# A change to a kernel

A Trainium2 kernel in Tile. Each change is traced through the code before it is run; then its result is given, and at the end why.

## The inputs

From the reference program:

~~~python
D_MODEL = 1024
BATCH = 1
SEQ = 256
DEPTH = 2
N_EVEN = (DEPTH + 1) // 2
N_ODD = DEPTH // 2
EPS = 1e-6
CONF_WIDTH = D_MODEL // 2
CONF_KERNEL = 31
LRU_WIDTH = D_MODEL // 2
LRU_HEADS = 8
LRU_HEAD_DIM = LRU_WIDTH // LRU_HEADS
LRU_CONV = 4
LRU_C = 8.0
AB_IN = 2 * CONF_WIDTH + 2 * LRU_WIDTH
AB_OUT = CONF_WIDTH + LRU_WIDTH
ML_HEADS = 8
ML_V_DIM = D_MODEL
ML_HEAD_V = ML_V_DIM // ML_HEADS
ML_HEAD_QK = ML_HEAD_V // 2
ML_QK_DIM = ML_HEADS * ML_HEAD_QK
ML_CHUNK = 64
ML_IN = 2 * ML_QK_DIM + 2 * ML_V_DIM + 2 * ML_HEADS
D_FF = int(math.ceil(8 * D_MODEL / 3 / 256)) * 256
GRID_W = 64
CTX_LEN = 256
N_Q_HEADS = 8
N_KV_HEADS = 2
GQA_GROUP = N_Q_HEADS // N_KV_HEADS
HEAD_DIM = 64
WINDOW = 128
ATT_BLOCK = 128
ROPE_BASE = 10000.0
Q_DIM = N_Q_HEADS * HEAD_DIM
KV_DIM = N_KV_HEADS * HEAD_DIM
SG_GROUPS = 8
SG_HEAD = 64
SG_WIDTH = SG_GROUPS * SG_HEAD
SG_CHUNK = 128
EVEN_IN = Q_DIM + 2 * KV_DIM + 2 * SG_WIDTH
EVEN_MIX = Q_DIM + SG_WIDTH
CONV_WIDTH = D_MODEL
def setup_inputs(seed=0):
    out = dict(first_inputs(seed))
    for name, value in second_inputs(seed + 1).items():
        if name != "x":
            out[name + "_2"] = value
    return out
def setup_inputs(seed=0):
    import zlib
    import numpy as np
    out = dict(_drawn_inputs(seed))
    spreads = {}
    factors = {'lru_b_a': 8.0,
     'lru_b_x': 8.0,
     'ctx_2': 6.314,
     'c_ctx_2': 2.826,
     'b_ada_2': 2.928,
     'g_norm2_2': 3.016,
     'attn_sink_2': 8.0,
     'g_sgu_2': 6.092,
     'b_spatial_2': 6.629,
     'b_router_group_2': 8.0,
     'b_router_expert_2': 8.0}
    for name, (base, spread) in spreads.items():
        noise = np.random.default_rng([zlib.crc32(name.encode()), seed]).standard_normal(out[name].shape)
        drawn = base * np.exp(spread * noise) if base else spread * noise
        out[name] = __import__('jax').numpy.asarray(drawn.astype(out[name].dtype))
    for name, factor in factors.items():
        out[name] = (out[name] * factor).astype(out[name].dtype)
    return out
~~~

## The kernel

This version passes the check below. Parts that the changes do not touch are left out, as marked.

~~~python
from contextlib import ExitStack, contextmanager
import numpy as np
import concourse.bass as bass
import concourse.tile as tile
from concourse import mybir
from concourse._compat import with_exitstack
from concourse.bass import ds
F32 = mybir.dt.float32
F32R = mybir.dt.float32r
U32 = mybir.dt.uint32
AF = mybir.ActivationFunctionType
ALU = mybir.AluOpType
AX = mybir.AxisListType
PSUM = bass.MemoryType.PSUM
S = 256
D = 1024
DFF = 2816
EPS = 1e-6
NEXP = 32
# ... lines 20 to 26 stand in the diff
LAST = 3
def chunks(w):
    f = w.shape[1]
    a = w.reshape(8, 128, f // 128, 128).transpose(2, 1, 0, 3)
    return [a[i].reshape(128, 1024) for i in range(f // 128)]
def krows(w):
    return [w[i * 128:(i + 1) * 128] for i in range(w.shape[0] // 128)]
def halves(w):
    r = []
    for h in range(2):
        for i in range(0, w.shape[0], 256):
            a = w[i:i + 256, 512 * h:512 * h + 512]
            r.append(a.reshape(2, 128, 512).transpose(1, 0, 2).reshape(128, 1024))
    return r
# ... lines 41 to 52 left out
for _name, _w in [
    ("ident", 128), ("mlmask", 256), ("ma", 128), ("mb", 128), ("rc", 256), ("rs", 256), ("perm", 128),
# ... lines 55 to 61 left out
def consts():
    f = np.float32
    c = np.zeros((128, NCST), f)
# ... lines 65 to 78 left out
    ang = np.concatenate([ar, ar, ac, ac], axis=1).T
    put("rc", np.tile(np.cos(ang.astype(np.float64)), (2, 1)))
    put("rs", np.tile(np.sin(ang.astype(np.float64)), (2, 1)))
    p = np.zeros((128, 128), f)
# ... lines 83 to 91 left out
def host_layout(inp):
# ... lines 93 to 95 left out
    st = []
    w = g["ab_w_in"][0]
    ch = chunks(w)
    st += [ch[j] for p in range(4) for j in (4 + p, p)]
    st += [ch[j] for p in range(4) for j in (12 + p, 8 + p)]
    kr = krows(g["ab_w_out"][0])
    st += kr[4:] + kr[:4]
    def ffn(l):
        a, b, c = chunks(g["ffn_w_gate"][l]), chunks(g["ffn_w_up"][l]), krows(g["ffn_w_down"][l])
        r = []
        for i in range(0, 22, 2):
            r += a[i:i + 2] + b[i:i + 2]
            if i:
                r += c[i - 2:i]
# ... lines 110 to 122 stand in the diff
    w = chunks(g["w_in_odd_2"][0])
    st += [w[j] for p in range(8) for j in (8 + p, 16 + p, p)]
# ... lines 125 to 132 stand in the diff
    def put(name, v):
        o, w = PCOLS[name]
        pc[:, o:o + w] = v
    def col(v):
        return np.asarray(v).reshape(-1, 128).T
    put("g_mix", col(g["pre_mix_g"]))
    put("g_ffn", col(g["pre_ffn_g"]))
    put("ab_b", col(g["ab_b_in"]))
    put("cconv_b", col(g["conf_conv_b"]))
# ... lines 142 to 147 left out
    put("lconv_w", g["lru_conv_w"][0].reshape(4, 4, 128).transpose(2, 1, 0).reshape(128, 16))
    put("cconv_w", g["conf_conv_w"][0].reshape(31, 4, 128).transpose(2, 1, 0).reshape(128, 124))
    put("ml_qkb", col(g["ml_b_in"][0, :1024]))
    gb = np.zeros((128, 1), f)
    gb[0:8, 0] = g["ml_b_in"][0, 3072:3080]
    gb[32:40, 0] = g["ml_b_in"][0, 3080:3088]
    put("ml_gb", gb)
    put("g_n1", col(g["g_norm1_2"]))
    put("g_n2", col(g["g_norm2_2"]))
    put("oconv_w", g["conv_w_2"][0].reshape(3, 8, 128).transpose(2, 1, 0).reshape(128, 24))
    put("bada", col(g["b_ada_2"]))
    put("bsp", g["b_spatial_2"][0].T)
    rb = np.zeros((128, 2), f)
# ... lines 161 to 166 left out
    br = np.zeros((11, 1024), f)
# ... lines 168 to 172 left out
    br[7] = g["g_final_2"]
    br[9], br[10] = g["c_2"][0], g["c_ctx_2"]
    br[8, :512] = g["g_sgu_2"][0]
    out["brow"] = br
    def bd(w):
        r = np.zeros((128, 4, 128), f)
        for h in range(8):
            o = 64 * (h % 2)
# ... lines 181 to 191 stand in the diff
    out["cst"] = consts()
    out["x"] = np.ascontiguousarray(g["x"][0])
    out["ctxt"] = np.ascontiguousarray(g["ctx_2"][0])
    out["wg"] = np.ascontiguousarray(g["w_gate_2"])
    out["wu"] = np.ascontiguousarray(g["w_up_2"])
    out["wd"] = np.ascontiguousarray(g["w_down_2"])
    return out
class K:
    def __init__(self, ctx, tc, A, out):
        self.ctx, self.tc, self.A, self.out = ctx, tc, A, out
        nc = self.nc = tc.nc
        self.const = ctx.enter_context(tc.tile_pool(name="const", bufs=1))
        self.sm = ctx.enter_context(tc.tile_pool(name="sm", bufs=4))
        self.brp = ctx.enter_context(tc.tile_pool(name="brp", bufs=2))
        self.wk = ctx.enter_context(tc.tile_pool(name="wk", bufs=2))
        self.taps = {}
        c = self.const
        self.x = c.tile([128, 2, D], F32, name="x")
        for t in range(2):
            nc.sync.dma_start(self.x[:, t], A["x"][128 * t:128 * t + 128])
        self.pc = c.tile([128, NPC], F32, name="pc")
        nc.scalar.dma_start(self.pc, A["pcol"])
        self.cst = c.tile([128, NCST], F32, name="cst")
        nc.scalar.dma_start(self.cst, A["cst"])
# ... lines 216 to 218 left out
        self.n_w = 0
# ... lines 220 to 223 left out
    def splitting(self):
        with self.tc.tile_pool(name="sp", bufs=SPB) as self.sp:
            yield
    @contextmanager
    def banks(self, **n):
        with ExitStack() as es:
            for name, k in n.items():
                setattr(self, name, es.enter_context(self.tc.tile_pool(name=name, bufs=k, space=PSUM)))
            yield
# ... lines 233 to 238 left out
    def slot(self):
# ... lines 240 to 242 left out
        for pool, b in self.rings:
            if i < b:
                return pool.tile([128, WT], F32, name="w")
# ... lines 246 to 252 left out
    def brow(self, name, n=D):
        t = self.brp.tile([128, D], F32, name="brow")
        i = BROW[name]
        self.nc.scalar.dma_start(t[:, :n], self.A["brow"][i:i + 1, :n].to_broadcast([128, n]))
        return t
    def next_w(self):
        i = self.n_w
        self.n_w += 1
        if i % 2 == 0:
            self.cur_w = self.slot()
            self.nc.sync.dma_start(self.cur_w, self.A["wst"][i // 2])
        return self.split(self.cur_w[:, (i % 2) * 1024:(i % 2) * 1024 + 1024])
    def split(self, w):
        n = w.shape[-1]
        hi = self.sp.tile([128, n], F32R, name="hi")
        lo = self.sp.tile([128, n], F32R, name="lo")
        self.nc.scalar.activation(hi, w, AF.Copy)
        self.nc.vector.tensor_sub(lo, w, hi.bitcast(F32))
        return hi, lo
    def split_to(self, hi, lo, v, eng=None):
        if eng == "v":
            self.nc.vector.tensor_copy(hi, v)
        else:
            self.nc.scalar.activation(hi, v, AF.Copy)
        self.nc.vector.tensor_sub(lo, v, hi.bitcast(F32))
    def mm(self, *a, **k):
        self.nc.tensor.matmul(*a, **k)
    def bank(self):
        return self.ps.tile([128, 512], F32, name="ps")
    def ws(self, xT, w=None, bank=None):
        hi, lo = w or self.next_w()
        hi = hi.rearrange("p (k f) -> p k f", k=8)
        lo = lo.rearrange("p (k f) -> p k f", k=8)
        o = (bank or self.bank)()[:, :S]
        xh, xl = xT
        for k in range(8):
            self.mm(o, hi[:, k], xh[:, k], start=(k == 0), stop=False)
            self.mm(o, hi[:, k], xl[:, k], start=False, stop=False)
            self.mm(o, lo[:, k], xh[:, k], start=False, stop=(k == 7))
        return o
    def acc4(self):
        return [[self.pa.tile([128, 512], F32, name="pa") for _ in range(2)] for _ in range(2)]
    def ts(self, acc, yh, yl, first, last):
        hi, lo = self.next_w()
# ... lines 297 to 301 left out
    def acc2(self):
        return [self.pa.tile([128, 512], F32, name="pa") for _ in range(2)]
    def half(self, xT):
        acc = self.acc2()
        for kp in range(4):
            hi, lo = self.next_w()
# ... lines 308 to 316 left out
    def ts_last(self, acc, ys, finish, first=False):
        ws = [self.next_w() for _ in ys]
# ... lines 319 to 327 left out
    def rstd(self, ss, n, w=1):
        nc = self.nc
        ms = self.sm.tile([128, 16], F32, name="ms")
        nc.vector.tensor_scalar(ms[:, :w], ss, 1.0 / n, EPS, op0=ALU.mult, op1=ALU.add)
        rs = self.sm.tile([128, 16], F32, name="rs")
        nc.gpsimd.tensor_tensor(rs[:, :w], ms[:, :w], self.mhalf[:, :w], op=ALU.pow)
        return rs[:, :w]
    def sumsq(self, v):
        j = self.wk.tile([128, D], mybir.dt.bfloat16, name="junk1", bufs=1)
        ss = self.sm.tile([128, 2], F32, name="ss")
        self.nc.scalar.activation(j[:, :v.shape[-1]], v, AF.Square, accum_out=ss[:, 0:1])
        return ss[:, 0:1]
    def meansq(self, hs, ss=None):
        if ss is None:
            ss = self.sm.tile([128, 2], F32, name="ss")
# ... lines 343 to 348 left out
    def rstd2(self, ss):
# ... lines 350 to 352 left out
        rs = self.sm.tile([128, 1], F32, name="rs2")
# ... lines 354 to 357 left out
    def norm_T(self, x, gcol, shcol=None, pool=None, xn=None, banks=None, ss=None):
        nc = self.nc
        hi = pool.tile([128, 8, S], F32R, name="xTh")
        lo = pool.tile([128, 8, S], F32R, name="xTl")
        if xn is None:
            xn = self.wk.tile([128, 2, D], F32, name="xn", bufs=1)
        banks = banks or [self.bank() for _ in range(4)]
        for t in range(2):
            rs = self.rstd2(ss[t] if ss else self.meansq(self.xhalf(x, t)))
            nc.vector.tensor_scalar(xn[:, t], x[:, t], rs, None, op0=ALU.mult)
            for k in range(8):
                o = 256 * (k % 2) + 128 * t
                nc.tensor.transpose(banks[k // 2][:, o:o + 128], xn[:, t, k * 128:k * 128 + 128], self.ident)
        for k in range(8):
            p = banks[k // 2][:, 256 * (k % 2):256 * (k % 2) + 256]
            if shcol is None:
                nc.scalar.activation(hi[:, k], p, AF.Copy, scale=gcol(k))
                nc.vector.scalar_tensor_tensor(lo[:, k], p, gcol(k), hi[:, k].bitcast(F32),
                                               op0=ALU.mult, op1=ALU.subtract)
            else:
                v = self.wk.tile([128, S], F32, name="hm")
                nc.scalar.activation(v, p, AF.Identity, scale=gcol(k), bias=shcol(k))
                self.split_to(hi[:, k], lo[:, k], v, "v")
        return hi, lo
    def post(self, acc, g):
        nc = self.nc
        self.xss = [None, None]
        def finish(t):
            ss = self.meansq(acc[t])
# ... lines 387 to 389 left out
            rs = self.rstd2(ss)
            self.add_x(t, tmp, rs)
        return finish
    def add_x(self, t, tmp, rs=None):
        nc = self.nc
        ss = self.sm.tile([128, 2], F32, name="xss")
# ... lines 396 to 407 left out
def phase_ab(self):
    nc, tc = self.nc, self.tc
    with ExitStack() as es:
        es.enter_context(self.banks(ps=4, pa=4))
        p = es.enter_context(tc.tile_pool(name="ab", bufs=1))
        w2 = es.enter_context(tc.tile_pool(name="ab2", bufs=2))
# ... lines 414 to 429 left out
        xT = self.norm_T(self.x, lambda k: self.pcol("g_mix", k), pool=p)
        y = p.tile([128, 4, S + 32], F32, name="yconf")
        nc.vector.memset(y[:, :, 0:32], 0.0)
        for c in range(4):
            pg = self.ws(xT)
# ... lines 435 to 441 left out
        for c in range(4):
            pr = self.ws(xT)
            nc.scalar.activation(rec[:, c, 4:], pr, AF.Identity, bias=self.pcol("ab_b", 12 + c))
            pg = self.ws(xT)
# ... lines 446 to 456 left out
                ps = self.ps.tile([128, 512], F32, name="ps")
# ... lines 458 to 483 left out
        for c in range(4 - PECONV, 4):
            ps = self.bank()
            for k in range(31):
# ... lines 487 to 489 left out
                self.mm(ps[:, :S], dg, y[:, c, 2 + k:2 + k + S], start=(k == 0), stop=(k == 30))
            nc.scalar.activation(z[:, c], ps[:, :S], AF.Identity, bias=self.pcol("cconv_b", c))
        ob = ones.to_broadcast([128, 128])
        ps = self.ps.tile([128, 512], F32, name="ps")
        for c in range(4):
            self.mm(ps[:, :S], ob, z[:, c], start=(c == 0), stop=(c == 3))
# ... lines 496 to 498 left out
        sq = y[:, :, 32:]
        nc.scalar.activation(sq, z, AF.Square)
        ps = self.ps.tile([128, 512], F32, name="ps")
        for c in range(4):
            self.mm(ps[:, :S], ob, sq[:, c], start=(c == 0), stop=(c == 3))
        vr = w2.tile([128, S], F32, name="vr", bufs=1)
        nc.vector.tensor_scalar(vr, ps[:, :S], EPS, None, op0=ALU.add)
        sd = w2.tile([128, S], F32, name="sd", bufs=1)
        nc.scalar.activation(sd, vr, AF.Sqrt)
        nc.vector.reciprocal(sd, sd)
        nc.vector.tensor_mul(mu, sd, sd)
        nc.vector.scalar_tensor_tensor(mu, vr, -0.5, mu, op0=ALU.mult, op1=ALU.mult)
        nc.vector.scalar_tensor_tensor(sd, mu, 1.5, sd, op0=ALU.add, op1=ALU.mult)
        nc.vector.tensor_mul(z, z, sd[:, None, :].to_broadcast([128, 4, S]))
        for c in range(4):
            nc.scalar.activation(z[:, c], z[:, c], AF.Silu, scale=self.pcol("cln_g", c), bias=self.pcol("cln_b", c))
            self.split_to(yh[:, c], yl[:, c], z[:, c])
# ... lines 516 to 521 left out
def log1p(self, out, z, tmp):
    nc = self.nc
    s, q = tmp
    nc.vector.tensor_scalar(q, z, 2.0, None, op0=ALU.add)
    nc.vector.reciprocal(q, q)
    nc.vector.tensor_mul(s, z, q)
    nc.vector.tensor_mul(q, s, s)
    nc.vector.tensor_scalar(out, q, 2.0 / 17, 2.0 / 15, op0=ALU.mult, op1=ALU.add)
    for c in (13, 11, 9, 7, 5, 3, 1):
        nc.vector.tensor_mul(out, out, q)
        nc.vector.tensor_scalar(out, out, 2.0 / c, None, op0=ALU.add)
# ... lines 533 to 535 left out
def phase_ffn(self, l, tiles):
    nc, tc = self.nc, self.tc
    with ExitStack() as es:
        es.enter_context(self.banks(ps=4, pa=4))
        p = es.enter_context(tc.tile_pool(name="ffn", bufs=1))
        w2 = es.enter_context(tc.tile_pool(name="ffn2", bufs=3))
        gpost = self.brow(f"post_ffn{l}")
        self.ada(es.enter_context(tc.tile_pool(name="adap", bufs=1)), tiles)
        xT = self.norm_T(self.x, lambda k: self.pcol("g_ffn", 8 * l + k), pool=p, ss=self.xss)
        acc = self.acc4()
        NC = DFF // 128
        def gate_up(c):
            g, u = self.ws2(xT, 2), None
            u = self.ws2(xT, 2)
            r = []
            for i in range(2):
# ... lines 552 to 557 left out
                self.split_to(yh, yl, y)
                r.append((yh, yl))
# ... lines 560 to 569 left out
        for i in range(4 - LAST):
            self.ts(acc, *before[1][i], False, False) if i < 2 else None
        ys = (before[1] + prev[1])[4 - LAST:]
        self.ts_last(acc, ys, self.post(acc, gpost))
    self.tap(f"ffn{l}", self.x.rearrange("p t d -> p (t d)"))
def ws2(self, xT, n):
    return [self.ws(xT) for _ in range(n)]
K.phase_ffn = phase_ffn
K.ws2 = ws2
# ... lines 579 to 596 stand in the diff
        nc.scalar.activation(ig, pg[0:8], AF.Identity, bias=self.pc[0:8, o_:o_ + 1])
# ... lines 598 to 604 stand in the diff
        o2, _ = PCOLS["ml_qkb"]
        for c in range(4):
            ps = self.ws(xT)
            for j in range(2):
                r = slice(64 * j, 64 * j + 64)
                nc.scalar.activation(kz[r, 2 * c + j], ps[r], AF.Identity, bias=self.pc[r, o2 + 4 + c:o2 + 5 + c])
# ... lines 611 to 617 stand in the diff
        nc.vector.tensor_tensor_scan(B, one.to_broadcast([8, S]), lf, 0.0, op0=ALU.mult, op1=ALU.add)
        g = gb[0:8]
        nc.vector.tensor_sub(g, ig, B)
# ... lines 621 to 627 stand in the diff
        for t in range(2):
            nc.tensor.transpose(ps[:, 64 * t:64 * t + 64], gb[:, 128 * t:128 * t + 128], self.ident[0:64, 0:64])
        nc.vector.tensor_copy(gn, ps[:, :128].rearrange("p (t c) -> p t c", t=2))
        en = p.tile([128, 2, 8], F32, name="en")
        nc.scalar.activation(en, gn[:, :, 32:40], AF.Exp, scale=-1.0)
        v = p.tile([128, 2, 8, 129], F32, name="v")
        nc.vector.memset(v[:, :, :, 128:129], 1.0)
        for hf in range(2):
            acc = self.half(xT)
            for t in range(2):
                nc.vector.tensor_add(v[:, t, 4 * hf:4 * hf + 4, 0:128],
# ... lines 639 to 644 stand in the diff
            self.mm(pq[:, 0:256], kz[:, h, 0:128], q[:, h // 2], start=True, stop=True)
            self.mm(pq[:, 256:384], kz[:, h, 128:256], q[:, h // 2, 128:256], start=True, stop=True)
            pm = self.bank()
            self.mm(pm[:, :S], self.ident[:, h:h + 1].to_broadcast([128, 128]), nM, start=True, stop=True)
            e = w2.tile([128, 384], F32, name="e")
            nc.vector.scalar_tensor_tensor(e[:, 0:256], pm[:, 0:256], gn[:, 0, h:h + 1], mask,
                                           op0=ALU.add, op1=ALU.min)
            nc.vector.scalar_tensor_tensor(e[:, 256:384], pm[:, 128:256], gn[:, 1, h:h + 1], mask[:, 0:128],
# ... lines 653 to 679 stand in the diff
        for hf in range(2):
            acc = self.half(xT)
# ... lines 682 to 689 stand in the diff
            ps = self.bank()
            for t in range(2):
                g = go[:, t, 128 * h:128 * h + 128]
                nc.vector.scalar_tensor_tensor(g, nd[:, t, h, 0:128], f[:, t, h:h + 1], g, op0=ALU.mult, op1=ALU.mult)
                nc.tensor.transpose(ps[:, 128 * t:128 * t + 128], g, self.ident)
            nc.scalar.activation(yh[:, h], ps[:, :S], AF.Copy)
            nc.vector.tensor_sub(yl[:, h], ps[:, :S], yh[:, h].bitcast(F32))
# ... lines 697 to 702 stand in the diff
    for k in range(yh.shape[1]):
        ps = self.ps.tile([128, 512], F32, name="ps")
        for t in range(2):
            nc.tensor.transpose(ps[:, t * 128:t * 128 + 128], v[:, t, k * 128:k * 128 + 128], self.ident)
        nc.scalar.activation(yh[:, k], ps[:, :S], AF.Copy)
        nc.vector.tensor_sub(yl[:, k], ps[:, :S], yh[:, k].bitcast(F32))
K.phase_ml = phase_ml
K.nat_T = nat_T
SEC = {"sh1": 0, "sc1": 1, "g1": 2, "sh2": 3, "sc2": 4, "g2": 5}
def ada_setup(self):
    c = self.const
    self.adac = c.tile([128, 2, 48], F32, name="adac")
    self.adax = c.tile([128, 16], F32, name="adax")
def ada(self, p, tiles):
    nc = self.nc
    cb = p.tile([128, 2, D], F32, name="cb")
    for j, n in ((0, "c"), (1, "cctx")):
        i = BROW[n]
        nc.scalar.dma_start(cb[:, j], self.A["brow"][i:i + 1].to_broadcast([128, D]))
    nc.scalar.activation(cb, cb, AF.Silu)
    o = PCOLS["bada"][0]
    with self.background():
        for i in tiles:
            w = p.tile([128, 2, D], F32, name="wa", bufs=3)
            nc.sync.dma_start(w, self.A["wada"][i].rearrange("p (a k) -> p a k", a=2))
            l, i = divmod(2 * i, 48)
            junk = p.tile([128, D], mybir.dt.bfloat16, name="aj")
            for j, d in ((0, self.adac[:, l]), (1, self.adax)):
                if j == 0 or (l == 0 and i < 16):
                    for a in range(2):
                        nc.vector.scalar_tensor_tensor(junk, w[:, a], 1.0, cb[:, j], op0=ALU.mult, op1=ALU.mult,
                                                       accum_out=d[:, i + a:i + a + 1])
                    nc.vector.tensor_add(d[:, i:i + 2], d[:, i:i + 2], self.pc[:, o + 48 * l + i:o + 48 * l + i + 2])
def adacol(self, l, name):
    o = 8 * SEC[name]
    return self.adac[:, l, o:o + 8]
def gain(self, gname, l, sc):
    o, _ = PCOLS[gname]
    G = self.sm.tile([128, 8], F32, name="G", bufs=2)
    self.nc.vector.scalar_tensor_tensor(G, sc, 1.0, self.pc[:, o + 8 * l:o + 8 * l + 8], op0=ALU.add, op1=ALU.mult)
    return G
def bcast_cols(self, col, dst):
    for h in range(2):
        ps = self.ps.tile([128, 512], F32, name="ps")
        for k in range(4):
            j = 4 * h + k
# ... lines 749 to 757 stand in the diff
    else:
        t = ps
# ... lines 760 to 769 stand in the diff
def ctx_setup(self, pool):
    nc = self.nc
# ... lines 772 to 794 stand in the diff
        po = outer.enter_context(tc.tile_pool(name="evo", bufs=1))
        yh = po.tile([128, 8, S], F32R, name="yh")
        yl = po.tile([128, 8, S], F32R, name="yl")
        with ExitStack() as es:
            es.enter_context(self.banks(ps=4, tp=1, pv=1, pa=2))
            p = es.enter_context(tc.tile_pool(name="ev", bufs=1))
            w2 = es.enter_context(tc.tile_pool(name="ev2", bufs=2))
            self.even_body(p, w2, yh, yl)
        tail()
        with self.banks(ps=4, pa=4):
            g1 = self.brp.tile([128, D], F32, name="brow")
            self.bcast_cols(self.adacol(0, "g1"), g1)
# ... lines 807 to 810 left out
            self.ts_last(acc, [(yh[:, k], yl[:, k]) for k in order[8 - LAST:]], self.gated_add(acc, g1))
    self.tap("mix0", self.x.rearrange("p t d -> p (t d)"))
def even_body(self, p, w2, yh, yl):
    nc = self.nc
    wsp = p.tile([128, 8, 128], F32, name="wsp")
    nc.scalar.dma_start(wsp, self.A["wsp"].rearrange("p (h i) -> p h i", h=8))
    gsgu = self.brow("g_sgu", 512)
    nsink = p.tile([128, 8], F32, name="nsink")
    o, _ = PCOLS["sink"]
    nc.vector.tensor_scalar(nsink, self.pc[:, o:o + 8], -1.0, None, op0=ALU.mult)
# ... lines 821 to 827 stand in the diff
    for t in range(2):
        mc, mk = (slice(384, 512), self.cs("ma")) if t == 0 else (slice(256, 384), self.cs("mb"))
        for c in range(4):
            self.attend(qr[:, c, 128 * t:128 * t + 128], c, mc, mk, nsink, w2,
                        yh[:, c, 128 * t:128 * t + 128], yl[:, c, 128 * t:128 * t + 128])
    ug = p.tile([128, 2, 512], F32, name="ug")
    z = p.tile([128, 2, 512], F32, name="z")
    acc = self.half(xT)
    for t in range(2):
        s = self.sm.tile([128, 4], F32, name="sgs")
        nc.scalar.activation(z[:, t], acc[t], AF.Gelu, accum_out=s[:, 0:1])
        nc.vector.tensor_scalar(s[:, 1:2], s[:, 0:1], 1.0 / 512, None, op0=ALU.mult)
        nc.vector.tensor_scalar(z[:, t], z[:, t], s[:, 1:2], None, op0=ALU.subtract)
        rs = self.rstd(self.sumsq(z[:, t]), 512)
        nc.vector.scalar_tensor_tensor(z[:, t], z[:, t], rs, gsgu[:, :512], op0=ALU.mult, op1=ALU.mult)
    acc = self.half(xT)
# ... lines 844 to 846 left out
    for hh in range(2):
        ps = self.bank()
        for i in range(4):
            h = 4 * hh + i
            self.mm(ps[:, 128 * i:128 * i + 128], wsp[:, h], z[:, :, 64 * h:64 * h + 64], start=True, stop=True)
        for i in range(4):
            h = 4 * hh + i
            u = ug[:, :, 64 * h:64 * h + 64]
            nc.vector.scalar_tensor_tensor(u, ps[:, 128 * i:128 * i + 128].rearrange("p (t c) -> p t c", t=2),
                                           self.pc[:, o + h:o + h + 1], u, op0=ALU.add, op1=ALU.mult)
    self.nat_T(ug, yh[:, 4:8], yl[:, 4:8])
def attend(self, q, c, mc, mk, nsink, w2, oh, ol):
    nc = self.nc
    st = self.sm.tile([128, 6, 2], F32, name="ast")
    P = w2.tile([128, 2, 512], F32, name="P")
    ns = nsink[:, c:8:4]
    for g in range(2):
        ps = self.bank()
        self.mm(ps, q, self.kc[:, g], start=True, stop=False)
        self.mm(ps[:, mc], self.ident, mk, start=False, stop=True)
        nc.vector.tensor_reduce(st[:, 0, g:g + 1], ps, axis=AX.X, op=ALU.max, negate=True)
        nc.vector.tensor_scalar(st[:, 1, g:g + 1], st[:, 0, g:g + 1], 0.125, ns[:, g:g + 1],
                                op0=ALU.mult, op1=ALU.min)
        nc.scalar.activation(P[:, g], ps, AF.Exp, scale=0.125, bias=st[:, 1, g:g + 1],
                             accum_out=st[:, 2, g:g + 1])
    nc.vector.tensor_sub(st[:, 3], st[:, 1], ns)
    nc.scalar.activation(st[:, 3], st[:, 3], AF.Exp)
    nc.vector.tensor_add(st[:, 4], st[:, 2], st[:, 3])
    nc.vector.reciprocal(st[:, 5], st[:, 4])
    for g in range(2):
        nc.vector.tensor_scalar(P[:, g], P[:, g], st[:, 5, g:g + 1], None, op0=ALU.mult)
    PT = w2.tile([128, 2, 4, 128], F32, name="PT")
    for g in range(2):
        pt = self.tp.tile([128, 512], F32, name="tp")
        for kb in range(4):
            nc.tensor.transpose(pt[:, 128 * kb:128 * kb + 128], P[:, g, 128 * kb:128 * kb + 128], self.ident)
        if g:
            nc.vector.tensor_copy(PT[:, g], pt.rearrange("p (k q) -> p k q", k=4))
        else:
            nc.scalar.activation(PT[:, g], pt.rearrange("p (k q) -> p k q", k=4), AF.Copy)
    po = self.pv.tile([128, 512], F32, name="pv")
    for kb in range(4):
        for g in range(2):
            r = slice(64 * g, 64 * g + 64)
            self.mm(po[r, 0:128], self.vc[:, kb, r], PT[:, g, kb], start=(kb == 0), stop=(kb == 3),
                    tile_position=(0, 64 * g))
    nc.scalar.activation(oh, po[:, 0:128], AF.Copy)
    nc.vector.tensor_sub(ol, po[:, 0:128], oh.bitcast(F32))
def gated_add(self, acc, g):
    nc = self.nc
    self.xss = [None, None]
    def finish(t):
        tmp = self.wk.tile([128, 2, 512], F32, name="ptmp")
# ... lines 900 to 903 left out
def rope(self, ps, out, pool):
    nc = self.nc
    t = pool.tile([128, S], F32, name="rt")
    nc.scalar.activation(t, ps, AF.Copy)
    pp = self.ps.tile([128, 512], F32, name="ps")
    self.mm(pp[:, :S], self.cs("perm"), t, start=True, stop=True)
    u = pool.tile([128, S], F32, name="ru")
    nc.vector.tensor_mul(u, pp[:, :S], self.cs("rs"))
    nc.vector.tensor_mul(out, t, self.cs("rc"))
    nc.vector.tensor_add(out, out, u)
def phase_odd(self):
    nc, tc = self.nc, self.tc
    with ExitStack() as es:
        es.enter_context(self.banks(ps=4, pa=4))
        p = es.enter_context(tc.tile_pool(name="od", bufs=1))
        w2 = es.enter_context(tc.tile_pool(name="od2", bufs=2))
        G1 = self.gain("g_n1", 1, self.adacol(1, "sc1"))
        sh = self.adacol(1, "sh1")
        xT = self.norm_T(self.x, lambda k: G1[:, k:k + 1], lambda k: sh[:, k:k + 1], pool=p)
# ... lines 923 to 927 left out
        for c in range(8):
            cg = self.ws(xT)
            t = w2.tile([128, S], F32, name="cg")
            nc.scalar.activation(t, cg, AF.Copy)
            xt = self.ws(xT)
# ... lines 933 to 935 left out
            for k in (1, 2):
                nc.vector.scalar_tensor_tensor(v, y[:, c, k:k + S], self.pcol("oconv_w", 3 * c + k), v,
                                               op0=ALU.mult, op1=ALU.add)
            bg = self.ws(xT)
            nc.vector.tensor_mul(v, bg, v)
            self.split_to(yh[:, c], yl[:, c], v)
        g1 = self.brp.tile([128, D], F32, name="brow")
        self.bcast_cols(self.adacol(1, "g1"), g1)
        acc = self.acc4()
        for k in range(8 - LAST):
# ... lines 946 to 952 stand in the diff
    nc = self.nc
    G2 = self.gain("g_n2", l, self.adacol(l, "sc2"))
    sh = self.adacol(l, "sh2")
    wr = p.tile([128, 8, 36], F32, name="wr")
    nc.scalar.dma_start(wr, self.A["wr"][l].rearrange("p (k e) -> p k e", k=8))
    xn = p.tile([128, 2, D], F32, name="XT", bufs=2)
    xh = p.tile([128, 2, D], F32R, name="xnh")
    xl = p.tile([128, 2, D], F32R, name="xnl")
    h2 = p.tile([128, 8, S], F32, name="XT", bufs=2)
    for t in range(2):
        rs = self.rstd2(self.xss[t])
        nc.vector.tensor_scalar(xn[:, t], self.x[:, t], rs, None, op0=ALU.mult)
    for k in range(8):
        ps = self.ps.tile([128, 512], F32, name="ps")
        for t in range(2):
            nc.tensor.transpose(ps[:, t * 128:t * 128 + 128], xn[:, t, k * 128:k * 128 + 128], self.ident)
        nc.scalar.activation(h2[:, k], ps[:, :S], AF.Identity, scale=G2[:, k:k + 1], bias=sh[:, k:k + 1])
    pl = self.ps.tile([128, 512], F32, name="ps")
    for k in range(8):
        self.mm(pl[0:36, :S], wr[:, k], h2[:, k], start=(k == 0), stop=(k == 7))
    for t in range(2):
        self.split_to(xh[:, t], xl[:, t], xn[:, t])
# ... lines 975 to 977 left out
    pt = self.ps.tile([128, 512], F32, name="ps")
    for t in range(2):
        nc.tensor.transpose(pt[:, 64 * t:64 * t + 36], lt[:, 128 * t:128 * t + 128], self.ident[0:36, 0:36])
    L = p.tile([128, 2, 36], F32, name="L")
    nc.vector.tensor_copy(L, pt[:, :128].rearrange("p (t e) -> p t e", t=2)[:, :, 0:36])
    gl, el = L[:, :, 0:4], L[:, :, 4:36]
    iota = self.cs("iota")
    sm = p.tile([128, 16, 2], F32, name="rsm")
# ... lines 986 to 990 left out
    gm, gs, gi, v0, v1, d, w0, w1 = (sm[:, i] for i in range(8))
    nc.vector.tensor_reduce(gm, gl, axis=AX.X, op=ALU.max)
    nc.vector.tensor_sub(q4[:, 0], gl, b4(gm))
    nc.scalar.activation(q4[:, 1], q4[:, 0], AF.Exp)
    nc.vector.tensor_reduce(gs, q4[:, 1], axis=AX.X, op=ALU.add)
    nc.vector.tensor_scalar(q4[:, 2], q4[:, 0], 0.0, -64.0, op0=ALU.is_equal, op1=ALU.mult)
    nc.vector.tensor_tensor(q4[:, 2], q4[:, 2], iota[:, None, 0:4].to_broadcast([128, 2, 4]), op=ALU.add)
    nc.vector.tensor_reduce(gi, q4[:, 2], axis=AX.X, op=ALU.min)
    nc.vector.tensor_tensor(q4[:, 3], q4[:, 2], b4(gi), op=ALU.is_equal)
    nc.vector.tensor_scalar(q4[:, 3], q4[:, 3], 1e30, -1e30, op0=ALU.mult, op1=ALU.add)
# ... lines 1001 to 1012 left out
    nc.vector.tensor_scalar(w0, d, 1.0, None, op0=ALU.add)
    nc.vector.tensor_mul(w0, w0, gs)
    nc.vector.reciprocal(w0, w0)
    nc.vector.tensor_mul(w1, w0, d)
    A = p.tile([128, 2, 32], F32, name="As")
# ... lines 1018 to 1020 left out
    nc.vector.tensor_tensor(A, i32, b32(tf[:, :, 0]), op=ALU.is_equal)
    nc.vector.tensor_tensor(A1, i32, b32(tf[:, :, 1]), op=ALU.is_equal)
    nc.vector.tensor_mul(W, A, b32(w0))
    nc.vector.tensor_add(A, A, A1)
# ... lines 1025 to 1030 left out
    pp = [self.ps.tile([128, 512], F32, name="ps") for _ in range(2)]
    self.mm(pp[0][:, 0:32], tri, A[:, 0], start=True, stop=True)
    self.mm(pp[1][:, 0:32], one.to_broadcast([128, 128]), A[:, 0], start=True, stop=False)
    self.mm(pp[1][:, 0:32], tri, A[:, 1], start=False, stop=True)
    for t in range(2):
        nc.vector.scalar_tensor_tensor(pos[:, t], pp[t][:, 0:32], 1.0, A[:, t], op0=ALU.add, op1=ALU.mult)
    nc.vector.tensor_scalar(pos, pos, -1.0, None, op0=ALU.add)
    mx = w2.tile([128, 1], F32, name="mx")
    nc.vector.tensor_reduce(mx, pos, axis=AX.XY, op=ALU.max)
    pm = self.ps.tile([128, 512], F32, name="ps")
    nc.tensor.transpose(pm[0:1, 0:128], mx, self.ident)
    m1 = w2.tile([1, 1], F32, name="m1")
    nc.vector.tensor_reduce(m1, pm[0:1, 0:128], axis=AX.X, op=ALU.max)
# ... lines 1044 to 1046 left out
def overflow(self, l, p, w2, g2, h2, pos, W, fl):
    nc, tc = self.nc, self.tc
    flag = nc.values_load(fl, min_val=0, max_val=1, skip_runtime_bounds_check_because="a comparison's result")
    with tc.If(flag):
# ... lines 1051 to 1056 left out
        with tc.For_i(0, NEXP, 1) as e:
            wc = w2.tile([128, 2], F32, name="wc")
# ... lines 1059 to 1062 left out
                ps = [self.ps.tile([128, 512], F32, name="ps") for _ in range(2)]
# ... lines 1064 to 1073 left out
            for t in range(2):
# ... lines 1075 to 1077 left out
                pt = self.ps.tile([128, 512], F32, name="ps")
# ... lines 1079 to 1118 left out
def phase_moe(self, l):
    nc, tc = self.nc, self.tc
    with ExitStack() as es:
        es.enter_context(self.banks(ps=4, pa=4))
        p = es.enter_context(tc.tile_pool(name="moe", bufs=1))
        w2 = es.enter_context(tc.tile_pool(name="moe2", bufs=2))
        g2 = self.brp.tile([128, D], F32, name="brow")
# ... lines 1126 to 1130 left out
        for g in range(NEXP // GE):
# ... lines 1132 to 1140 left out
            XT = p.tile([128, 8, GE * SLOT], F32, name="XT", bufs=2)
            for k in range(8):
                ps = self.ps.tile([128, 512], F32, name="ps")
                o = ps[:, :GE * SLOT]
                for t in range(2):
                    r = P[:, t].rearrange("p a b -> p (a b)")
                    self.mm(o, xh[:, t, 128 * k:128 * k + 128], r, start=(t == 0), stop=False)
                    self.mm(o, xl[:, t, 128 * k:128 * k + 128], r, start=False, stop=(t == 1))
                nc.scalar.activation(XT[:, k], o, AF.Identity, scale=G2[:, k:k + 1], bias=sh[:, k:k + 1])
            ys, pts = [], []
            for pr in range(GE // 2):
                es_ = (e0 + 2 * pr, e0 + 2 * pr + 1)
                gu = []
                for _ in range(2):
                    wt = self.expert_pair(l)
                    ps = self.ps.tile([128, 512], F32, name="ps")
                    for k in range(8):
                        for j in range(2):
                            s0 = SLOT * (2 * pr + j)
                            self.mm(ps[64 * j:64 * j + 64], XT[:, k, s0:s0 + SLOT],
                                    wt[j][k // 4][:, 512 * (k % 4):512 * (k % 4) + 512],
                                    start=(k == 0), stop=(k == 7), tile_position=(0, 64 * j))
                    gu.append(ps)
# ... lines 1164 to 1166 left out
                pt = self.ps.tile([128, 512], F32, name="ps")
                for k in range(4):
                    nc.tensor.transpose(pt[:, 128 * k:128 * k + 128], hid[:, 128 * k:128 * k + 128], self.ident)
                hT = w2.tile([128, 4, 128], F32, name="hT")
                nc.scalar.activation(hT, pt.rearrange("p (k s) -> p k s", k=4), AF.Copy)
                wt = self.expert_pair(l)
                py = [self.pa.tile([128, 512], F32, name="pa") for _ in range(2)]
                for k in range(4):
                    for h in range(2):
                        for j in range(2):
                            o = 1024 * (k % 2) + 512 * h
                            self.mm(py[h][64 * j:64 * j + 64], hT[:, k, 64 * j:64 * j + 64],
                                    wt[j][k // 2][:, o:o + 512],
                                    start=(k == 0), stop=(k == 3), tile_position=(0, 64 * j))
                y = w2.tile([128, D], F32, name="y")
                nc.vector.tensor_copy(y[:, 0:512], py[0])
                nc.scalar.activation(y[:, 512:], py[1], AF.Copy)
                ys.append(y)
                pt = self.ps.tile([128, 512], F32, name="ps")
                for t in range(2):
                    nc.tensor.transpose(pt[:, 128 * t:128 * t + 128],
                                        Pw[:, t, 2 * pr:2 * pr + 2].rearrange("p a b -> p (a b)"), self.ident)
                PT = w2.tile([128, 2, 128], F32, name="PTm")
                nc.scalar.activation(PT, pt[:, :S].rearrange("p (t s) -> p t s", t=2), AF.Copy)
                pts.append(PT)
            for t in range(2):
                for h in range(2):
                    c = slice(512 * h, 512 * h + 512)
                    po = self.pa.tile([128, 512], F32, name="pa")
                    for i in range(GE // 2):
                        self.mm(po, pts[i][:, t], ys[i][:, c], start=(i == 0), stop=(i == GE // 2 - 1))
                    tmp = self.wk.tile([128, 512], F32, name="ptmp")
# ... lines 1199 to 1201 left out
def final(self):
    nc = self.nc
    g = self.brow("g_final")
    for t in range(2):
        rs = self.rstd(self.sumsq(self.x[:, t]), D)
        o = self.wk.tile([128, D], F32, name="xn", bufs=1)
        nc.vector.scalar_tensor_tensor(o, self.x[:, t], rs, g, op0=ALU.mult, op1=ALU.mult)
        nc.sync.dma_start(self.out[128 * t:128 * t + 128], o)
for _f in (load_expert, prefetch, expert_pair, route, overflow, phase_moe, final):
    setattr(K, _f.__name__, _f)
@with_exitstack
def kernel_body(ctx: ExitStack, tc: tile.TileContext, A, out: bass.AP):
    k = K(ctx, tc, A, out)
    k.ada_setup()
    with ExitStack() as right:
        with k.splitting(), tc.tile_pool(name="kvp", bufs=1) as kvp, tc.tile_pool(name="ring1", bufs=R1) as ring1:
            k.rings = [(ring1, R1)]
            k.ctx_setup(kvp)
# ... lines 1220 to 1227 stand in the diff
                k.n_load = 0
                old, k.rings, k.n_ring = (k.rings, k.n_ring), k.rings2, 0
                k.prefetch(0, R2A)
                k.rings, k.n_ring = old
            k.phase_even(tail)
        k.rings2.append((right.enter_context(tc.tile_pool(name="ring2b", bufs=R2B, side="right")), R2B))
        k.rings, k.n_ring = k.rings2, R2A
        k.prefetch(0, R2B)
        k.phase_moe(0)
        with k.splitting():
            k.phase_odd()
# ... lines 1239 to 1241 left out
        with k.banks(ps=1):
            k.final()
_OUT = ((1, S, D), "float32")
def kernel(**inputs):
# ... lines 1246 to 1248 left out
    arrays, A = {}, {}
    for name, a in host_layout(inputs).items():
        arrays[f"in_{name}_dram"] = a
        A[name] = nc.dram_tensor(f"in_{name}_dram", a.shape, mybir.dt.from_np(a.dtype), kind="ExternalInput").ap()
    out = nc.dram_tensor("out_0_dram", _OUT[0], mybir.dt.from_np(np.dtype(_OUT[1])), kind="ExternalOutput").ap()
    with tile.TileContext(nc) as tc:
        kernel_body(tc, A, out[0])
    r = _run(nc, [arrays], core_ids=[0])
    return r.results[0]["out_0_dram"]
~~~

## The check

Each version is built for the chip and then run in the instruction-level simulator with its race detector on. The run must end, and the outputs must be finite and agree with the reference within bounds. A version can fail by a data race, a semaphore race, a deadlock, NaN or inf, wrong values, a read of memory that it has not written, or a refusal by the build. The simulator fills memory that was never written with NaN and refuses most reads of bytes that still belong to an earlier tile. Tile gives a tile its slot at its first write; tiles of one tag take their slots in the order in which the code first writes them, while other ready work may be reordered; a deadlock over slots is found when the kernel is built.

## Change 1, to the kernel above

~~~diff
--- before.py
+++ after.py
@@ -20,7 +20,7 @@
 SLOT = 64
 WT = 2048
 SPB = 3
-R1 = 6
+R1 = 5
 ADAB = 2
 R2A = 7
 R2B = 4
@@ -110,13 +110,19 @@
         return r + c[20:]
     st += ffn(0)
     w = g["ml_w_in"][0]
-    st += chunks(w[:, :1024]) + halves(w[:, 1024:2048]) + halves(w[:, 2048:3072])
+    mg = np.zeros((1024, 128), f)
+    mg[:, 0:8] = w[:, 3072:3080]
+    mg[:, 32:40] = w[:, 3080:3088]
+    st += chunks(mg) + chunks(w[:, :1024]) + halves(w[:, 1024:2048]) + halves(w[:, 2048:3072])
     st += krows(g["ml_w_out"][0])
+    w = g["w_in_even_2"][0]
+    kvw = chunks(w[:, 512:768])
+    st += kvw
+    st.append(np.zeros((128, 1024), f))
     st += ffn(1)
-    w = g["w_in_even_2"][0]
     q = w[:, :512].reshape(1024, 2, 4, 64).transpose(0, 2, 1, 3).reshape(1024, 512)
     zu = np.concatenate([w[:, 1280:1792], w[:, 768:1280]], axis=1)
-    st += chunks(w[:, 512:768]) + chunks(q) + halves(zu)
+    st += kvw + chunks(q) + halves(zu)
     wo = g["w_out_even_2"][0]
     att = wo[:512].reshape(2, 4, 64, 1024).transpose(1, 0, 2, 3).reshape(512, 1024)
     st += krows(wo[512:]) + krows(att)
@@ -125,8 +131,6 @@
     st += krows(g["w_out_odd_2"][0])
     st = np.stack(st).reshape(-1, 2, 128, 1024).transpose(0, 2, 1, 3).reshape(-1, 128, WT)
     out["wst"] = np.ascontiguousarray(st)
-    wc = chunks(g["w_in_even_2"][0][:, 512:768])
-    out["wctx"] = np.ascontiguousarray(np.stack(wc).transpose(1, 0, 2).reshape(128, WT))
     a = g["w_ada_2"].reshape(2, 1024, 24, 2, 128).transpose(0, 2, 4, 3, 1)
     out["wada"] = np.ascontiguousarray(a).reshape(48, 128, WT)
     pc = np.zeros((128, NPC), f)
@@ -181,11 +185,6 @@
             r[o:o + 64, h // 2, o:o + 64] = w[0, h]
         return r.reshape(128, 512)
     out["lrug"] = np.concatenate([bd(g["lru_w_a"]), bd(g["lru_w_x"])], axis=1)
-    mg = np.zeros((128, 8, 128), f)
-    w = g["ml_w_in"][0].reshape(8, 128, 3088).transpose(1, 0, 2)
-    mg[:, :, 0:8] = w[:, :, 3072:3080]
-    mg[:, :, 32:40] = w[:, :, 3080:3088]
-    out["mlg"] = mg.reshape(128, 1024)
     out["wsp"] = np.ascontiguousarray(g["w_spatial_2"][0].transpose(2, 0, 1)).reshape(128, 1024)
     wr = np.concatenate([g["w_router_group_2"], g["w_router_expert_2"]], axis=2)
     out["wr"] = np.ascontiguousarray(wr.reshape(2, 8, 128, 36).transpose(0, 2, 1, 3)).reshape(2, 128, 288)
@@ -579,18 +578,16 @@
 def phase_ml(self):
     nc, tc = self.nc, self.tc
     with ExitStack() as es:
-        es.enter_context(self.banks(ps=4, pa=4))
+        first = es.enter_context(ExitStack())
+        first.enter_context(self.banks(ps=6, pa=2))
         p = es.enter_context(tc.tile_pool(name="ml", bufs=1))
         w2 = es.enter_context(tc.tile_pool(name="ml2", bufs=2))
-        mlg = p.tile([128, 1024], F32, name="mlg")
-        nc.scalar.dma_start(mlg, self.A["mlg"])
-        mg = self.split(mlg)
         gpost = self.brow("post_mix1")
         vb = self.brow("ml_vb")
         xT = self.norm_T(self.x, lambda k: self.pcol("g_mix", 8 + k), pool=p, ss=self.xss)
         one = p.tile([8, 1], F32, name="one")
         nc.vector.memset(one, 1.0)
-        pg = self.ws(xT, mg)
+        pg = self.ws(xT)
         gt = p.tile([8, 5, S], F32, name="gt")
         ig, f, l1, z, q_ = (gt[:, i] for i in range(5))
         o_, _ = PCOLS["ml_gb"]
@@ -598,7 +595,7 @@
         nc.scalar.activation(f, pg[32:40], AF.Identity, bias=self.pc[32:40, o_:o_ + 1])
         q = p.tile([128, 4, S], F32, name="q")
         kz = p.tile([128, 8, S], F32, name="kz")
-        nc.vector.memset(kz, 0.0)
+        nc.gpsimd.memset(kz, 0.0)
         for c in range(4):
             ps = self.ws(xT)
             nc.scalar.activation(q[:, c], ps, AF.Identity, bias=self.pcol("ml_qkb", c))
@@ -611,7 +608,7 @@
         nc.vector.scalar_tensor_tensor(z, f, -1.0, f, op0=ALU.mult, op1=ALU.max)
         nc.scalar.activation(z, z, AF.Exp, scale=-1.0)
         gb = p.tile([64, S], F32, name="gb")
-        nc.vector.memset(gb, 0.0)
+        nc.gpsimd.memset(gb, 0.0)
         self.log1p(l1, z, [gb[0:8], q_])
         lf, B, M = z, q_, l1
         nc.vector.scalar_tensor_tensor(lf, f, 0.0, l1, op0=ALU.min, op1=ALU.subtract)
@@ -621,7 +618,7 @@
         nc.vector.tensor_tensor_scan(M, g, g, 0.0, op0=ALU.max, op1=ALU.max)
         nc.vector.tensor_add(gb[32:40], B, M)
         nM = p.tile([128, S], F32, name="nM")
-        nc.vector.memset(nM, 0.0)
+        nc.gpsimd.memset(nM, 0.0)
         nc.vector.tensor_scalar(nM[0:8], M, -1.0, None, op0=ALU.mult)
         gn = p.tile([128, 2, 64], F32, name="gn")
         ps = self.ps.tile([128, 512], F32, name="ps")
@@ -639,6 +636,8 @@
                                      acc[t].rearrange("p (a b) -> p a b", a=4),
                                      vb[:, 512 * hf:512 * hf + 512].rearrange("p (a b) -> p a b", a=4))
         nd = p.tile([128, 2, 8, 129], F32, name="nd")
+        ss = p.tile([128, 2, 8], F32, name="hss")
+        f = p.tile([128, 2, 8], F32, name="f")
         mask = self.cs("mlmask")
         for h in range(8):
             pq = self.bank()
@@ -653,27 +652,25 @@
                                            op0=ALU.add, op1=ALU.min)
             nc.scalar.activation(e, e, AF.Exp)
             nc.vector.scalar_tensor_tensor(e, pq[:, 0:384], 0.125, e, op0=ALU.mult, op1=ALU.mult)
-            n0 = self.ps.tile([128, 512], F32, name="ps")
-            self.mm(n0[:, 0:129], e[:, 0:128], v[:, 0, h], start=True, stop=True)
-            n1 = self.ps.tile([128, 512], F32, name="ps")
-            self.mm(n1[:, 0:129], e[:, 128:256], v[:, 0, h], start=True, stop=False)
-            self.mm(n1[:, 0:129], e[:, 256:384], v[:, 1, h], start=False, stop=True)
-            nc.scalar.activation(nd[:, 0, h], n0[:, 0:129], AF.Copy)
-            nc.scalar.activation(nd[:, 1, h], n1[:, 0:129], AF.Copy)
-        f = p.tile([128, 2, 8], F32, name="f")
-        for t in range(2):
-            sm = self.sm.tile([128, 4, 8], F32, name="mls", bufs=2)
-            sq = w2.tile([128, 8, 128], F32, name="sq", bufs=1)
-            den = nd[:, t, :, 128]
-            nc.vector.scalar_tensor_tensor(sm[:, 0], den, -1.0, den, op0=ALU.mult, op1=ALU.max)
-            nc.vector.tensor_max(sm[:, 0], sm[:, 0], en[:, t])
-            nc.vector.reciprocal(sm[:, 1], sm[:, 0])
-            nc.scalar.activation(sq, nd[:, t, :, 0:128], AF.Square)
-            nc.vector.tensor_reduce(sm[:, 2], sq, axis=AX.X, op=ALU.add)
-            nc.vector.tensor_mul(sm[:, 3], sm[:, 1], sm[:, 1])
-            nc.vector.tensor_mul(sm[:, 2], sm[:, 2], sm[:, 3])
-            rs = self.rstd(sm[:, 2], 128, 8)
-            nc.vector.tensor_mul(f[:, t], rs, sm[:, 1])
+            pn = self.bank()
+            self.mm(pn[:, 0:129], e[:, 0:128], v[:, 0, h], start=True, stop=True)
+            self.mm(pn[:, 129:258], e[:, 128:256], v[:, 0, h], start=True, stop=False)
+            self.mm(pn[:, 129:258], e[:, 256:384], v[:, 1, h], start=False, stop=True)
+            nc.scalar.activation(nd[:, :, h], pn[:, 0:258].rearrange("p (t d) -> p t d", t=2), AF.Copy)
+            for t in range(2):
+                j = w2.tile([128, 128], mybir.dt.bfloat16, name="hj")
+                nc.scalar.activation(j, nd[:, t, h, 0:128], AF.Square, accum_out=ss[:, t, h:h + 1])
+            if h % 4 == 3:
+                c = slice(h - 3, h + 1)
+                sm = self.sm.tile([128, 4, 2, 4], F32, name="mls", bufs=2)
+                den = nd[:, :, c, 128]
+                nc.vector.scalar_tensor_tensor(sm[:, 0], den, -1.0, den, op0=ALU.mult, op1=ALU.max)
+                nc.vector.tensor_max(sm[:, 0], sm[:, 0], en[:, :, c])
+                nc.vector.reciprocal(sm[:, 1], sm[:, 0])
+                nc.vector.tensor_mul(sm[:, 3], sm[:, 1], sm[:, 1])
+                nc.vector.tensor_mul(sm[:, 2], ss[:, :, c], sm[:, 3])
+                rs = self.rstd(sm[:, 2].rearrange("p t h -> p (t h)"), 128, 8).rearrange("p (t h) -> p t h", t=2)
+                nc.vector.scalar_tensor_tensor(f[:, :, c], rs, 0.5, sm[:, 1], op0=ALU.mult, op1=ALU.mult)
         ob = self.brow("ml_ob")
         hg = self.brow("head_g")
         go = kz.rearrange("p (t a) s -> p t (a s)", t=2)
@@ -682,8 +679,11 @@
             c = slice(512 * hf, 512 * hf + 512)
             for t in range(2):
                 nc.vector.tensor_add(go[:, t, c], acc[t], ob[:, c])
-                nc.scalar.activation(go[:, t, c], go[:, t, c], AF.Sigmoid)
-                nc.vector.tensor_mul(go[:, t, c], go[:, t, c], hg[:, c])
+                nc.scalar.activation(go[:, t, c], go[:, t, c], AF.Tanh, scale=0.5)
+                nc.vector.scalar_tensor_tensor(go[:, t, c], go[:, t, c], 1.0, hg[:, c], op0=ALU.add, op1=ALU.mult)
+        cT = self.ctx_norm(es.enter_context(tc.tile_pool(name="mlc", bufs=1)))
+        first.close()
+        es.enter_context(self.banks(ps=4, pa=4))
         yh, yl = xT
         acc = self.acc4()
         for h in range(8):
@@ -697,6 +697,8 @@
             if h < 8 - LAST:
                 self.ts(acc, yh[:, h], yl[:, h], h == 0, False)
         self.ts_last(acc, [(yh[:, h], yl[:, h]) for h in range(8 - LAST, 8)], self.post(acc, gpost))
+        self.kv(cT, 0, False, w2)
+        self.n_w += 1
     self.tap("x3", self.x.rearrange("p t d -> p (t d)"))
 def nat_T(self, v, yh, yl):
     nc = self.nc
@@ -749,9 +751,9 @@
             self.mm(ps[:, 128 * k:128 * k + 128], col[:, j:j + 1].to_broadcast([128, 128]), self.ident,
                     start=True, stop=True)
         self.nc.scalar.activation(dst[:, 512 * h:512 * h + 512], ps, AF.Copy)
-def kv(self, xT, w, off, rope, w2, bank=None):
+def kv(self, xT, off, rope, w2):
     nc, kc, vc = self.nc, self.kc, self.vc
-    ps = self.ws(xT, w(0), bank)
+    ps = self.ws(xT)
     if rope:
         t = w2.tile([128, S], F32, name="kt")
         self.rope(ps, t, w2)
@@ -760,10 +762,10 @@
     for g in range(2):
         r = slice(64 * g, 64 * g + 64)
         nc.scalar.activation(kc[r, g, off:off + S], t[r], AF.Copy)
-    ps = self.ws(xT, w(1), bank)
+    ps = self.ws(xT)
     t = w2.tile([128, S], F32, name="vt")
     nc.scalar.activation(t, ps, AF.Copy)
-    pt = (bank or self.bank)()
+    pt = self.bank()
     for i in range(2):
         nc.tensor.transpose(pt[:, 128 * i:128 * i + 128], t[:, 128 * i:128 * i + 128], self.ident)
     nc.vector.tensor_copy(vc[:, off // 128:off // 128 + 2], pt[:, :S].rearrange("p (a b) -> p a b", a=2))
@@ -772,23 +774,14 @@
     self.kc = pool.tile([128, 2, 2 * S], F32, name="kc")
     self.vc = pool.tile([128, 4, 128], F32, name="vc")
     nc.vector.memset(self.kc, 0.0)
-def phase_ctx(self, cp):
+def ctx_norm(self, cp):
     nc = self.nc
-    cx = cp.tile([128, 2, D], F32, name="cx")
+    cx = self.wk.tile([128, 2, D], F32, name="xn", bufs=1)
     nc.scalar.dma_start(cx, self.A["ctxt"].rearrange("(t p) d -> p t d", p=128))
-    wctx = cp.tile([128, WT], F32, name="wctx")
-    nc.scalar.dma_start(wctx, self.A["wctx"])
     G = cp.tile([128, 8], F32, name="Gc")
     o, _ = PCOLS["g_n1"]
     nc.vector.scalar_tensor_tensor(G, self.adax[:, 8:16], 1.0, self.pc[:, o:o + 8], op0=ALU.add, op1=ALU.mult)
-    cT = self.norm_T(cx, lambda k: G[:, k:k + 1], lambda k: self.adax[:, k:k + 1], pool=cp, xn=cx)
-    def w(j):
-        v = wctx[:, 1024 * j:1024 * j + 1024]
-        hi = cp.tile([128, 1024], F32R, name="chi")
-        lo = cp.tile([128, 1024], F32R, name="clo")
-        self.split_to(hi, lo, v)
-        return hi, lo
-    self.kv(cT, w, 0, False, cp)
+    return self.norm_T(cx, lambda k: G[:, k:k + 1], lambda k: self.adax[:, k:k + 1], pool=cp, xn=cx)
 def phase_even(self, tail):
     nc, tc = self.nc, self.tc
     with ExitStack() as outer:
@@ -821,7 +814,7 @@
     G1 = self.gain("g_n1", 0, self.adacol(0, "sc1"))
     sh = self.adacol(0, "sh1")
     xT = self.norm_T(self.x, lambda k: G1[:, k:k + 1], lambda k: sh[:, k:k + 1], pool=p, ss=self.xss)
-    self.kv(xT, lambda j: None, S, True, w2)
+    self.kv(xT, S, True, w2)
     qr = p.tile([128, 4, S], F32, name="qr")
     for c in range(4):
         self.rope(self.ws(xT), qr[:, c], w2)
@@ -946,7 +939,7 @@
             self.ts(acc, yh[:, k], yl[:, k], k == 0, False)
         self.ts_last(acc, [(yh[:, k], yl[:, k]) for k in range(8 - LAST, 8)], self.gated_add(acc, g1))
     self.tap("mix1", self.x.rearrange("p t d -> p (t d)"))
-for _f in (ada_setup, ada, adacol, gain, bcast_cols, kv, ctx_setup, phase_ctx, phase_even, even_body, attend, gated_add, rope, phase_odd):
+for _f in (ada_setup, ada, adacol, gain, bcast_cols, kv, ctx_setup, ctx_norm, phase_even, even_body, attend, gated_add, rope, phase_odd):
     setattr(K, _f.__name__, _f)
 I32 = mybir.dt.int32
 def route(self, l, p, w2):
@@ -1220,8 +1213,6 @@
             k.phase_ab()
             k.phase_ffn(0, range(0, 20))
             k.phase_ml()
-            with tc.tile_pool(name="cx", bufs=1) as cp, k.banks(ps=3):
-                k.phase_ctx(cp)
             k.phase_ffn(1, range(20, 48))
             def tail():
                 k.rings2 = [(right.enter_context(tc.tile_pool(name="ring2a", bufs=R2A, side="right")), R2A)]
~~~

### Trace

1. The diff, in order.
 - `R1 = 5`: ring of weight slots, 8 KiB each, loses one.
 - `host_layout`: the gate weights and the context K/V weights move into `wst`, with one zero chunk as padding. `wctx` and `mlg` go.
 - `phase_ml`: PSUM pools become `ps=6, pa=2` until `first.close()`, then `ps=4, pa=4`. The gate weight comes from `next_w`.
 - Three memsets (`kz`, `gb`, `nM`) move to GpSimd.
 - Head loop: one bank `pn` for both row tiles, sums of squares in `hss`, the scale `f` computed every four heads, tags `hj` and `mls`.
 - Output gate: `Tanh` replaces `Sigmoid`, with a factor 0.5 in `f`.
 - `ctx_norm` in pool `mlc`, then `kv` and `self.n_w += 1` at the end.
 - `kv` loses two parameters; `phase_ctx` goes.

2. Does the stream still line up? `phase_ab` takes 8+8+8 = 24 chunks and `ffn(0)` takes 22·3 = 66, so ML starts at index 90. Host ML block: 1 + 8 + 8 + 8 + 8 = 33, then `kvw` 2 and the zero chunk 1, total 36, so FFN 1 starts at 126.
 Consumer: `pg` 90; q and k 91–98; v halves 99–106; gate halves 107–114; `ts` for h=0..4 115–119; `ts_last` 120–122; `kv` 123 and 124; the skip passes 125. Next is 126, which is even and loads `wst[63]`. The even phase needs 2+4+8+8 = 22 and the odd phase 24+8 = 32, so the reshape by 2 stays whole.

3. Index 123 is odd and uses `self.cur_w` loaded at 122, inside `ts_last`. No call takes another slot between the two, so the handle is right. At 124 a new slot loads both chunk 124 and the zeros. `ts_last` holds three `hi`/`lo` pairs against `SPB = 3`. The fourth split, in `kv`, waits for matmuls already issued and independent of it, so no cycle arises.

4. Gate weight layout: `chunks(mg)` with one column block gives `[p, 8, 128]`, the same bytes as the old `mg.reshape(128, 1024)`. Columns 0–7 and 32–39 match `pg[0:8]` and `pg[32:40]`. `w` is rebound to the even weights before `ffn(1)`, which does not use it, and `zu` and `q` read it afterwards. No printed reader of `mlg` or `wctx` remains.

5. PSUM count: 6+2 = 8 banks, later 4+4 = 8. `norm_T` takes four `ps` banks at most; each head takes `pq`, `pm`, `pn`. `half` takes both `pa` banks. Can `pa=2` block? For hf=1, `acc2` needs the hf=0 tiles, whose only readers are the `tensor_add` into `v` or `go`.

6. The row buffers deserve a closer look, since `brp` has two slots: `gpost` stays to the end, so `ob` follows `vb`, and `hg` needs the release of `ob`. The last read of `ob` is `tensor_add(go[:, t, c], acc[t], ob[:, c])` at hf=1. That add needs hf=1's `acc`, which now needs the hf=0 adds, and those need `ob` only, not `hg`. The hf=0 multiply by `hg` is in place on `go`, after the PSUM bank is freed. So the chain is add hf0, half hf1, add hf1, `hg` load, multiplies: acyclic provided ready adds may pass the waiting multiply, an allowance the earlier `ob`/`hg` order also required.

7. `pn`: the matmul to columns 0–128 starts and stops. The second starts at 129–257 of the same bank, which by the Trainium skill's PSUM page clears written bits over the bank but not data. The third matmul adds to columns 129–257, whose bits the second has just set. Columns 0–128 receive nothing more. 258 columns are 1032 bytes, inside 2 KiB. The one ACT copy rearranged to `t=2, d=129` matches `nd[:, :, h]`.

8. `ss[:, t, h:h+1]` is written for each h and t before `h % 4 == 3` reads `ss[:, :, c]`: at h=3, c is 0–3; at h=7, 4–7. `sm[:, 0]`, `den`, `en[:, :, c]` are all [128,2,4]. `sm[:, 2]` flattens contiguously to 8 columns, within the 16 of `ms`. `f` is written for all 8 heads. The old `f` view of `gt` was last read by `lf`, before the rebind. The accumulator output is F32; only the discarded `hj` is bf16, as in `sumsq`.

9. Arithmetic: sigmoid(x) = 0.5·(tanh(x/2)+1). `go` holds (tanh+1)·hg and `f` holds 0.5·rs/den, so the product equals the old one.

10. GpSimd memsets target SBUF tiles only, legal since PSUM is not touched. Later ACT and VectorE writes overlap the same tiles, so Tile's write-after-write tracking orders them across engines. The zero rows of `kz` and `nM` remain written before use.

11. `ctx_norm`: `cx` takes tag `xn` (one slot), whose prior tile was last read by transposes in the first `norm_T`. `norm_T` receives `xn=cx`, so it takes no second tile of that tag. `adax` is filled by tiles 0–7 in FFN 0. `cT` lives in `mlc`, separate from `xT`, which becomes `yh, yl`; `kv` reads `cT` after that and finds it intact.

12. `first.close()` ends the two PSUM pools while SBUF pools opened later remain. The values read later, among them `go`, `cT`, `nd`, `f`, are in SBUF. `self.ps` and `self.pa` are rebound by the new `banks`. PSUM is a separate space whose only open pools are these two, closed in reverse order. The second close by `es` finds an empty stack.

13. Space in `phase_ml`: `mlc` adds 16 KiB, `vt`/`kt` up to 4, `hj` 0.5; removed are `mlg` 4, `sq` 4 and one ring slot 8. Net about +4.5 KiB. The exact total cannot be formed, because the `pcol` and `cst` widths are omitted. A sum from printed tiles with estimates for those comes near 190 KiB against about 208.

14. No fault emerges. The riskiest access is `kv` at 123–124 across the odd boundary, closed by `self.n_w += 1` with `st.append(np.zeros((128, 1024), f))`. Residual doubt sits in the mid-phase PSUM pool swap and the `hg` wait. The forecast is a pass.

Verdict before the run: it passes the check (chance of passing: 86 in 100).

### Result

The version passed the check.

## Why change 1 passed

A near version deadlocked:

~~~text
DeadlockException: Deadlock detected!
Tile xTh_4180 (needed by I-4224, InstTensorCopy from kernel.py::273) is waiting for a slot of tag 'xTh' (without tag= or offset=, a tile's tag is its name) of pool 'ml' (bufs=1); all of that tag's slots are held by xTh_3318.
Tile hm_4230 (needed by I-4231, InstActivation from kernel.py::378) is waiting for a slot of tag 'hm' (without tag= or offset=, a tile's tag is its name) of pool 'wk' (bufs=2); all of that tag's slots are held by hm_4222, hm_4226.
[cut]
~~~

From that version to this one:

~~~diff
--- before.py
+++ after.py
@@ -682,5 +682,5 @@
                 nc.scalar.activation(go[:, t, c], go[:, t, c], AF.Tanh, scale=0.5)
                 nc.vector.scalar_tensor_tensor(go[:, t, c], go[:, t, c], 1.0, hg[:, c], op0=ALU.add, op1=ALU.mult)
-        cT = self.ctx_norm(p)
+        cT = self.ctx_norm(es.enter_context(tc.tile_pool(name="mlc", bufs=1)))
         first.close()
         es.enter_context(self.banks(ps=4, pa=4))
~~~

The easiest place to break is the context normalisation, inserted while `xT` is still needed. `norm_T` always allocates `xTh` and `xTl` from the pool it is given, and afterwards `yh, yl = xT` writes and reads the first pair until `ts_last`. This version gives the context its own pool: `self.ctx_norm(es.enter_context(tc.tile_pool(name="mlc", bufs=1)))`.

The near version passed `p`, the pool "ml". Its message names the result: `xTh_4180` waits for a slot held by `xTh_3318`, in a tag with bufs=1. By the code, I-4224, InstTensorCopy, is the first write of the new tile, the `tensor_copy(hi, v)` in `split_to`. It and the next copy into that tile (k=1) each read an `hm` tile, so `hm_4222` and `hm_4226` stay held and `hm_4230` cannot start.

The old tile is freed only after the projection's last read of `yh`. The rest of the cycle is cut. Likely it closes through PSUM: the transposed context stays in four `ps` banks until `hm` takes it, while after `first.close()` the new `banks(ps=4, pa=4)` need all eight, and the projection draws its banks there.

The rule, from the message: a tile waits while all slots of its tag in its pool are held. With "mlc" the two pairs share no slot, so the context can finish and free the banks.

The trace in hindsight. Step 11 decided it: "`cT` lives in `mlc`, separate from `xT`". It used the separation to show that the contents stay intact and did not ask about the slot wait that the near version hit. Step 12 checked the pool swap for live values, not for banks that must drain first.

Step 14 named `kv` at 123–124 as the riskiest access, but the near version broke at the `ctx_norm` line. Recounted, only the net in step 13 is off.

Step 13's total "near 190 KiB" rested on left-out widths; its net of 4.5 KiB is too high, because `kv` allocates `kt` only when `rope` is true and it is False here, so only `vt` adds 2 KiB and the net is about 2.5 KiB. The result settles its fit, and both doubts of step 14, the PSUM pool swap and the `hg` wait, for the build and simulator. A chip was not run.

To carry over. When a helper that allocates fixed tags is called again while its first result is still needed, check that the pool has a free slot for each tag, and that work waiting on that slot does not hold banks which the first result's remaining readers need.
